# A change to a kernel

A Trainium2 kernel in Tile for eight cores. Each change is traced through the code before it is run; then its result is given, and at the end why.

## The inputs

From the reference program:

~~~python
D_MODEL = 1024
BATCH = 1
SEQ = 512
DEPTH = 1
MLA_HEADS = 8
MLA_Q_RANK = 384
MLA_KV_RANK = 256
MLA_NOPE = 64
MLA_ROPE = 32
MLA_V = 64
ROPE_BASE = 10000.0
DIFF_HEADS = 4
DIFF_D = 64
IN_SPLITS = (MLA_Q_RANK, MLA_KV_RANK, MLA_ROPE,
             2 * DIFF_HEADS * DIFF_D, 2 * DIFF_HEADS * DIFF_D, DIFF_HEADS * 2 * DIFF_D)
IN_WIDTH = sum(IN_SPLITS)
IN_OFFSETS = tuple(int(v) for v in np.cumsum(IN_SPLITS)[:-1])
REL_BUCKETS = 32
REL_MAX_DIST = 128
MEM_LEN = 256
MEM_HEADS = 4
MEM_HEAD_DIM = D_MODEL // MEM_HEADS
D_FF = 2816
Q_BLOCK = 128
ALPHA = (2.0 * DEPTH) ** 0.25
BETA = (8.0 * DEPTH) ** -0.25
LN_EPS = 1e-5
RMS_EPS = 1e-6
kernel_name = "hybrid_mla_diffattn_macaron_deepnorm"
~~~

The reference program's inputs, by name, type and shape, before any split over the cores:

~~~text
x: bfloat16 [1, 512, 1024]
mem: bfloat16 [1, 256, 1024]
rel_bias: bfloat16 [32, 8]
ffn1_w1: bfloat16 [1, 1024, 2816]
ffn1_w3: bfloat16 [1, 1024, 2816]
ffn1_w2: bfloat16 [1, 2816, 1024]
ln1_g: bfloat16 [1, 1024]
ln1_b: bfloat16 [1, 1024]
w_in: bfloat16 [1, 1024, 2208]
q_norm_g: bfloat16 [1, 384]
kv_norm_g: bfloat16 [1, 256]
w_q_b: bfloat16 [1, 384, 768]
w_kv_b: bfloat16 [1, 256, 1024]
lam_q1: bfloat16 [1, 64]
lam_k1: bfloat16 [1, 64]
lam_q2: bfloat16 [1, 64]
lam_k2: bfloat16 [1, 64]
diff_norm_g: bfloat16 [1, 128]
w_gate: bfloat16 [1, 1024, 2048]
b_gate: bfloat16 [1, 2048]
w_up_mla: bfloat16 [1, 512, 1024]
w_up_diff: bfloat16 [1, 512, 1024]
w_o: bfloat16 [1, 1024, 1024]
ln2_g: bfloat16 [1, 1024]
ln2_b: bfloat16 [1, 1024]
mem_w_q: bfloat16 [1, 1024, 1024]
mem_w_kv: bfloat16 [1, 1024, 2048]
mem_w_o: bfloat16 [1, 1024, 1024]
ln3_g: bfloat16 [1, 1024]
ln3_b: bfloat16 [1, 1024]
ffn2_w1: bfloat16 [1, 1024, 2816]
ffn2_w3: bfloat16 [1, 1024, 2816]
ffn2_w2: bfloat16 [1, 2816, 1024]
ln4_g: bfloat16 [1, 1024]
ln4_b: bfloat16 [1, 1024]
~~~

## The kernel

This version passes the check below.

~~~python
import math
import numpy as np
import concourse.bass as bass
from concourse import mybir
BF = mybir.dt.bfloat16
F16 = mybir.dt.float16
F32 = mybir.dt.float32
ALU = mybir.AluOpType
ACTF = mybir.ActivationFunctionType
AX = mybir.AxisListType
GROUPS = [list(range(8))]
SHARD = ("core_a", "core_b", "hbm")
ALPHA = 2.0 ** 0.25
NEG = -1e30
def input_shard_spec():
    return {
        "rel_bias": (None, SHARD),
        "ffn1_w1": (None, None, SHARD),
        "ffn1_w3": (None, None, SHARD),
        "ffn1_w2": (None, SHARD, None),
        "ffn2_w1": (None, None, SHARD),
        "ffn2_w3": (None, None, SHARD),
        "ffn2_w2": (None, SHARD, None),
        "w_gate": (None, None, SHARD),
        "b_gate": (None, SHARD),
        "w_q_b": (None, None, SHARD),
        "w_kv_b": (None, None, SHARD),
    }
def _bucket(n):
    n = np.maximum(n, 0)
    nf = np.maximum(n, 1).astype(np.float32)
    large = 16 + (np.log(nf / np.float32(16)) / np.float32(math.log(128 / 16)) * np.float32(16)).astype(np.int32)
    large = np.minimum(large, 31)
    return np.where(n < 16, n, large)
def _tables():
    p = np.arange(128)
    ident = np.eye(128, dtype=np.float32)
    same = (p[:, None] % 64 == p[None, :] % 64).astype(np.float32)
    avg = 0.5 * same
    dif = avg * np.where(p[:, None] < 64, 1.0, -1.0)
    anti = ident[::-1].copy()
    mask = np.where(p[:, None] >= p[None, :], 0.0, NEG)
    squares = np.concatenate([ident, avg, dif, anti, mask], axis=1).astype(np.float32)
    inv = 10000.0 ** (-np.arange(0, 32, 2, dtype=np.float32) / np.float32(32))
    ang = np.arange(512, dtype=np.float32)[:, None] * inv[None, :].astype(np.float32)
    cos, sin = np.cos(ang).astype(np.float32), np.sin(ang).astype(np.float32)
    sc = np.float32(96 ** -0.5)
    ropeq = np.concatenate([cos.T, cos.T, -sin.T, sin.T], axis=0) * sc
    ropek = np.concatenate([cos, cos, -sin, sin], axis=1)
    n = np.arange(640) * -1 + 511
    onehot = np.zeros((33, 640), np.float32)
    ok = n >= 0
    onehot[_bucket(n)[ok], np.nonzero(ok)[0]] = 1.0
    onehot[32, ~ok] = 1.0
    par = np.zeros((8, 128, 2), np.float32)
    for r in range(8):
        par[r, :, r % 2] = 0.5
    f = np.float32
    return squares.astype(f), ropeq.astype(f), ropek.astype(f), onehot.astype(f), par.astype(f)
def kernel(tc, ins, outs):
    nc = tc.nc
    out = outs[0]
    pe, dve, act, pool_e, sp = nc.tensor, nc.vector, nc.scalar, nc.gpsimd, nc.sync
    squares, ropeq, ropek, onehot, par = _tables()
    c_sq = nc.inline_tensor(squares, name="c_squares")
    c_rq = nc.inline_tensor(ropeq, name="c_ropeq")
    c_rk = nc.inline_tensor(ropek, name="c_ropek")
    c_oh = nc.inline_tensor(onehot, name="c_onehot")
    c_par = nc.inline_tensor(par, name="c_par")
    pid = sp.partition_id()
    def gate(dmas, after):
        for d in dmas:
            tc.add_manual_dep(d.ins, after.ins.name,
                              mybir.DependencyInfo(mybir.DependencyClass.Sync, mybir.DependencyReason.DATA), reason="prefetch window")
    with (
        tc.sbuf_pool(name="sb", bufs=1) as sb,
        tc.psum_pool(name="ps", bufs=1) as ps,
        tc.tile_pool(name="dr", bufs=1, space=bass.MemoryType.DRAM) as dr,
        tc.manual_schedule(),
    ):
        def st(name, shape, dt, tag=None):
            return sb.tile(shape, dt, name=name, tag=tag or name)
        def pt(name, shape, bank, dt=F32):
            return ps.tile(shape, dt, name=name, tag=f"bank{bank}")
        def kk(j):
            return j // 2 + 4 * (j % 2)
        warm = st("warm", [128, 512], BF)
        dve.memset(warm[:], 0.0)
        xs = st("xs", [128, 4, 1024], BF, tag="big_a")
        x_v = ins["x"][0].rearrange("(t p) d -> p t d", p=128)
        sqf = st("sqf", [128, 384], F32)
        def ffn_tiles(pfx):
            w13 = st(pfx + "_w13", [128, 8, 2, 352], BF, tag="w13")
            w2 = st(pfx + "_w2", [128, 3, 1024], BF, tag="w2")
            vs = [ins[f"{pfx}_w{i}"][0].rearrange("(k p) f -> p k f", p=128) for i in (1, 3)]
            return w13, w2, vs, ins[pfx + "_w2"][0]
        w13a, w2a, vs, v2 = ffn_tiles("ffn1")
        sp.dma_start(out=xs[:, :, 0:256], in_=x_v[:, :, 0:256])
        act.dma_start(out=sqf[:, 0:128], in_=c_sq[:, 0:128])
        for c in range(4):
            k0 = 2 * c
            sp.dma_start(out=w13a[:, k0:k0 + 2, 0, :], in_=vs[0][:, k0:k0 + 2, :])
            act.dma_start(out=w13a[:, k0:k0 + 2, 1, :], in_=vs[1][:, k0:k0 + 2, :])
            if c < 3:
                sp.dma_start(out=xs[:, :, 256 * c + 256:256 * c + 512], in_=x_v[:, :, 256 * c + 256:256 * c + 512])
        sp.dma_start(out=w2a[:, 0:2, :], in_=v2[0:256, :].rearrange("(k p) d -> p k d", p=128))
        sp.dma_start(out=w2a[0:96, 2, :], in_=v2[256:352, :])
        ohb = st("ohb", [33, 640], BF, tag="th0")
        pool_e.dma_start(out=ohb[:], in_=c_oh[:, :])
        relb = st("relb", [33, 1], BF)
        pool_e.memset(relb[:], NEG)
        pool_e.dma_start(out=relb[0:32, :], in_=ins["rel_bias"][:, :])
        pool_e.dma_start(out=sqf[:, 128:384], in_=c_sq[:, 128:384])
        jmb = st("jmb", [128, 256], BF)
        pool_e.dma_start(out=jmb[:], in_=c_sq[:, 384:640])
        gvec = st("gvec", [56, 128], BF)
        row = 0
        grow = {}
        for nm in ("ln1_g", "ln1_b", "ln2_g", "ln2_b", "ln3_g", "ln3_b", "q_norm_g", "kv_norm_g", "diff_norm_g", "b_gate"):
            n = ins[nm].shape[1] // 128
            pool_e.dma_start(out=gvec[row:row + n, :], in_=ins[nm][0].rearrange("(k p) -> k p", p=128))
            grow[nm] = row
            row += n
        lamv = st("lamv", [128, 4, 64], BF)
        for i, nm in enumerate(("lam_q1", "lam_k1", "lam_q2", "lam_k2")):
            pool_e.dma_start(out=lamv[:, i, :], in_=ins[nm][0:1, :].broadcast_to([128, 64]))
        mems = st("mems", [128, 2, 1024], BF, tag="wA")
        sp.dma_start(out=mems[:], in_=ins["mem"][0].rearrange("(t p) d -> p t d", p=128))
        wmk = st("wmk", [128, 8, 128], BF, tag="r1")
        wmv = st("wmv", [128, 8, 128], BF, tag="r2")
        wmkv_v = ins["mem_w_kv"][0].rearrange("(k p) f -> p k f", p=128)
        sp.dma_start(out=wmk[:], in_=wmkv_v[:, :, bass.ds(pid * 128, 128)])
        sp.dma_start(out=wmv[:], in_=wmkv_v[:, :, bass.ds(pid * 128 + 1024, 128)])
        gsb = st("gsb", [1, 640], BF, tag="th1")
        gdr = dr.tile([1, 640], BF, name="gdr")
        hank = st("hank", [128, 512], BF)
        g0 = gdr[:]
        def bias_table():
            for i in range(2):
                gps = pt(f"gps{i}", [1, 320], 6 + i)
                pe.matmul(gps[:], lhsT=relb[:], rhs=ohb[:, i * 320:(i + 1) * 320], start=True, stop=True)
                dve.tensor_copy(gsb[:, i * 320:(i + 1) * 320], gps[:])
            sp.dma_start(out=gdr[:], in_=gsb[:])
            base_loads()
        xown = st("xown", [128, 512], BF)
        x_rows = ins["x"][0, bass.ds(pid * 64, 64), :]
        winc = st("winc", [128, 8, 672], BF)
        win_v = ins["w_in"][0].rearrange("(k p) f -> p k f", p=128)
        wqk = st("wqk", [128, 8, 128], BF)
        wvd = st("wvd", [128, 8, 128], BF)
        wqb = st("wqb", [128, 3, 96], BF)
        wkvb = st("wkvb", [128, 2, 128], BF)
        rqt = st("rqt", [128, 512], F32)
        rkt = st("rkt", [128, 64], F32)
        part = st("part", [128, 2], F32)
        def base_loads():
            sp.dma_start(out=xown[0:64, :], in_=x_rows[:, 0:512])
            sp.dma_start(out=xown[64:128, :], in_=x_rows[:, 512:1024])
            for k0 in range(0, 8, 2):
                sp.dma_start(out=winc[:, k0:k0 + 2, :], in_=win_v[:, k0:k0 + 2, 0:672])
            sp.dma_start(out=hank[:], in_=bass.AP(tensor=g0.tensor, offset=g0.offset, ap=[[1, 128], [1, 512]]))
            sp.dma_start(out=rkt[64:128, :], in_=c_rk[bass.ds(pid * 64, 64), :])
            sp.dma_start(out=part[:], in_=c_par[bass.ds(pid, 1), :, :].rearrange("o p t -> (o p) t"))
            sp.dma_start(out=wqk[:, :, 0:64], in_=win_v[:, :, bass.ds(pid * 64 + 672, 64)])
            sp.dma_start(out=wqk[:, :, 64:128], in_=win_v[:, :, bass.ds(pid * 64 + 1184, 64)])
        paced = []
        def bulk(out_ap, in_ap, after=None, pace=True):
            d = sp.dma_start(out=out_ap, in_=in_ap)
            if pace and len(paced) >= 3:
                gate([d], paced[-3])
            if after is not None:
                gate([d], after)
            paced.append(d)
        idb = st("idb", [128, 128], BF)
        dve.tensor_copy(idb[:], sqf[:, 0:128])
        idh = st("idh", [128, 128], F16)
        dve.tensor_copy(idh[:], sqf[:, 0:128])
        a_hi = float(np.float16(ALPHA))
        a_lo = float(np.float16(ALPHA - a_hi))
        alh = st("alh", [128, 2, 128], F16)
        dve.tensor_scalar(out=alh[:, 0, :], in0=sqf[:, 0:128], scalar1=a_hi, scalar2=None, op0=ALU.mult)
        dve.tensor_scalar(out=alh[:, 1, :], in0=sqf[:, 0:128], scalar1=a_lo, scalar2=None, op0=ALU.mult)
        avg = sqf[:, 128:256]
        dif = sqf[:, 256:384]
        wps = pt("wps", [128, 512], 0)
        for i in range(5):
            pe.matmul(wps[:], lhsT=warm[:, 0:128], rhs=warm[:], start=True, stop=True)
        onesd = st("onesd", [128, 128], BF)
        pool_e.memset(onesd[:], 1.0 / 128)
        onesh = st("onesh", [128, 128], F16)
        pool_e.memset(onesh[:], 1.0)
        dq = st("dq", [128, 512], F16)
        dk = st("dk", [128, 512], F16)
        pool_e.memset(dq[64:128, :], 0.0)
        pool_e.memset(dk[64:128, :], 0.0)
        xT = st("xT", [128, 8, 512], BF, tag="big_b")
        def x_chunk(k):
            tp = pt(f"xtp{k}", [128, 4, 128], 6 + k % 2, BF)
            for t in range(4):
                pe.transpose(tp[:, t, :], xs[:, t, k * 128:(k + 1) * 128], idb[:])
            src = tp[:].rearrange("p t c -> p (t c)")
            if k % 2 == 0:
                dve.tensor_copy(xT[:, k, :], src)
            else:
                act.copy(xT[:, k, :], src)
        LANDED = ((0, 0, 256), (1, 0, 128), (1, 128, 256))
        HB = ((4, 1), (0, 4), (5, 3))
        PIECES = ((0, 256), (256, 128), (384, 128))
        def receivers(nm):
            return [st(f"{nm}rcv{q}", [128, 8, w], BF, tag=f"rcv{q}") for q, (_, w) in enumerate(PIECES)]
        MS = ((0, 128), (128, 128), (256, 96))
        def ffn(rhs, w13, w2, nm, cc, sems, rcv, before=None):
            hp = [[pt(f"{nm}h{m}{i}", [128, 512], 2 * m + i) for i in range(2)] for m in range(3)]
            for ks in (range(0, 4), range(4, 8)):
                order = [(k, m) for k in ks for m in range(3)] if ks[0] == 0 else [(k, m) for m in range(3) for k in ks]
                for k, m in order:
                    if before is not None:
                        before(k, m)
                    o, n = MS[m]
                    j = k if nm == "f1" else (4, 0, 1, 2, 3, 5, 6, 7)[k]
                    for i in range(2):
                        pe.matmul(hp[m][i][0:n, :], lhsT=w13[:, k if nm == "f1" else kk(j), i, o:o + n], rhs=rhs(j),
                                  start=k == 0, stop=k == 7)
            aT = st(nm + "aT", [128, 3, 512], BF, tag="aT")
            sl = st(nm + "sl", [128, 3, 512], BF, tag="sl")
            for m in range(3):
                n = MS[m][1]
                act.activation(sl[0:n, m, :], hp[m][0][0:n, :], ACTF.Silu)
                dve.tensor_tensor(out=aT[0:n, m, :], in0=hp[m][1][0:n, :], in1=sl[0:n, m, :], op=ALU.mult)
            outs_ = []
            for q, (c0, w) in enumerate(PIECES):
                snd = st(f"{nm}snd{q}", [128, 8, w], BF, tag=f"snd{q}")
                per = min(512 // w, 4)
                for g in range(0, 8 // per, 2):
                    ops = [pt(f"{nm}o{q}{g + e}", [128, per, w], (6, 7, 0, 1)[g + e] if q == 0 else ((2, 3), (6, 7))[q - 1][e]) for e in range(2)]
                    for ms in ((0, 1), (2,)):
                        for e, op in enumerate(ops):
                            for s in range(per):
                                t0 = (per * (g + e) + s) * 64
                                for m in ms:
                                    n = MS[m][1]
                                    for h in range(2):
                                        pe.matmul(op[h * 64:(h + 1) * 64, s, :], lhsT=aT[0:n, m, t0:t0 + 64],
                                                  rhs=w2[0:n, m, h * 512 + c0:h * 512 + c0 + w],
                                                  start=m == 0 and s == 0, stop=m == 2, skip_group_check=True)
                    for e, op in enumerate(ops):
                        dst = snd[:, per * (g + e):per * (g + e + 1), :]
                        if e == 0:
                            act.activation(dst, op[:], ACTF.Copy, scale=0.5)
                        else:
                            evac = dve.tensor_scalar(out=dst, in0=op[:], scalar1=0.5, scalar2=None, op0=ALU.mult)
                inc = cc.remote_dma_broadcast_einops(rcv[q][:], snd[:], remote_sem=sems[q], rearrange="R p S f -> S p R f")
                cc.wait_inc(sems[q], inc, acquire=[rcv[q][:]])
            return evac
        half = st("halfc", [128, 1], F32)
        pool_e.memset(half[:], -0.5)
        epsv = st("epsv", [128, 3], F32)
        pool_e.memset(epsv[:, 0:1], 0.0)
        pool_e.memset(epsv[:, 1:2], 1e-5)
        pool_e.memset(epsv[:, 2:3], 1e-6)
        warm_count = [0]
        def keep_warm(n):
            if n:
                wps = pt(f"wps{warm_count[0]}", [128, 512], 0)
                warm_count[0] += 1
                for _ in range(n):
                    pe.matmul(wps[:], lhsT=idb[:], rhs=warm[:], start=True, stop=True)
        def norm(ys, nm, fill=(lambda: None, lambda: None), cols=((0, 0, 256), (1, 0, 256))):
            n = len(cols)
            bs = st(f"{nm}bs", [128, n, 6], F32, tag=f"bs{n}")
            sp_ = pt(nm + "sps", [128, 2], 6)
            pe.matmul(sp_[:], lhsT=avg, rhs=epsv[:, 0:2], start=True, stop=False, skip_group_check=True)
            for i, (q, c0, c1) in enumerate(cols):
                dve.bn_stats(out=bs[:, i, :], in_=ys[q][:, c0:c1])
            mv = st(nm + "mv", [128, 2], F32, tag="mv")
            dve.bn_aggr(out=mv[:], in_=bs[:].rearrange("p a b -> p (a b)"))
            fill[0]()
            pe.matmul(sp_[:], lhsT=avg, rhs=mv[:], start=False, stop=True, skip_group_check=True)
            mp_ = pt(nm + "mps", [128, 1], 3)
            pe.matmul(mp_[:], lhsT=avg, rhs=mv[:, 0:1], start=True, stop=True)
            mean = mp_
            fill[1]()
            d2 = st(nm + "d2", [128, 1], F32, tag="d2")
            act.activation(d2[:], sp_[:, 0:1], ACTF.Square, bias=mv[:, 0:1], scale=-1.0)
            std = st(nm + "std", [128, 1], F32, tag="std")
            act.activation(std[:], sp_[:, 1:2], ACTF.Sqrt, bias=d2[:], scale=1.0)
            rstd = st(nm + "rstd", [128, 1], F32, tag="rstd")
            def finish():
                dve.reciprocal(out=rstd[:], in_=std[:])
            return mean, rstd, finish
        def table(func):
            wsil = st(f"tab{len(tabs)}", [128, 1], F32, tag="tab")
            tabs.append(0)
            act.activation(wsil[:], ones1[:], func)
        tabs = []
        ones1 = st("ones1", [128, 1], F32)
        pool_e.memset(ones1[:], 1.0)
        def ln_T(ys, nm, gi, bi, fill=None, **kw):
            mean, rstd, finish = norm(ys, nm, fill or (lambda: None, lambda: keep_warm(5)), **kw)
            finish()
            nmr = st(nm + "nmr", [128, 1], F32, tag="nmr")
            dve.scalar_tensor_tensor(out=nmr[:], in0=mean[:], scalar=-1.0, in1=rstd[:], op0=ALU.mult, op1=ALU.mult)
            xh = st(nm + "xh", [128, 512], F16, tag="xh")
            dve.tensor_scalar(out=xh[:, 0:256], in0=ys[0], scalar1=mean[:], scalar2=rstd[:], op0=ALU.subtract, op1=ALU.mult)
            act.activation(xh[:, 256:512], ys[1], ACTF.Identity, bias=nmr[:], scale=rstd[:])
            tps = [pt(nm + f"tp{i}", [128, n], bank, F16) for i, (n, bank) in enumerate(((256, 7), (128, 6), (64, 3), (64, 2)))]
            hT = st(nm + "hT", [128, 8, 64], F16)
            for b in range(3):
                pe.transpose(tps[b // 2][:, (b % 2) * 128:(b % 2) * 128 + 128], xh[:, b * 128:(b + 1) * 128], idh[:])
            for h in range(2):
                r = slice(h * 64, h * 64 + 64)
                pe.transpose(tps[2 + h][:], xh[r, 384:512], idh[r, r])
            gains = [gT[:, o:o + 8].rearrange("p (h b) -> p b h", h=2)[:, 0:2, :].rearrange("p b (h o) -> p b h o", o=1).broadcast_to([128, 2, 2, 64]) for o in (gi, bi)]
            hm = st(nm + "hm", [128, 2, 2, 64], F32, tag="hm")
            dve.tensor_tensor(out=hm[:], in0=tps[0][:].rearrange("p (b h t) -> p b h t", b=2, h=2), in1=gains[0], op=ALU.mult)
            dve.tensor_tensor(out=hT[:, 0:4, :].rearrange("p (b h) t -> p b h t", h=2), in0=hm[:], in1=gains[1], op=ALU.add)
            for j in (4, 7, 5, 6):
                k = kk(j)
                src, g, o = tps[(1, 1, 2, 3)[j - 4]][:, (j == 5) * 64:(j == 5) * 64 + 64], gT[:, gi + k:gi + k + 1], gT[:, bi + k:bi + k + 1]
                if j == 7:
                    dve.tensor_scalar(out=hT[:, j, :], in0=src, scalar1=g, scalar2=o, op0=ALU.mult, op1=ALU.add)
                else:
                    op = act.activation(hT[:, j, :], src, ACTF.Identity, bias=o, scale=g)
            hT_ops.append(op)
            if nm != "l1":
                keep_warm(3)
            return hT
        hT_ops = []
        def residual(yt, hT, start=True):
            for q in range(2):
                for b in (2 * q, 2 * q + 1):
                    for a in range(2):
                        for h in range(2):
                            pe.matmul(yt[q][h * 64:(h + 1) * 64, (b % 2) * 128:(b % 2) * 128 + 128],
                                      lhsT=hT[:, 2 * b + h, :], rhs=alh[:, a, :],
                                      start=start and b % 2 == 0 and a == 0, stop=False, skip_group_check=True)
        def reduce8(yt, rcv, pieces=range(len(PIECES)), start=False):
            for q in pieces:
                c0, w = PIECES[q]
                for r in range(8):
                    pe.matmul(yt[c0 // 256][:, c0 % 256:c0 % 256 + w], lhsT=idb[:], rhs=rcv[q][:, r, :], start=start and r == 0 and c0 % 256 == 0, stop=r == 7, skip_group_check=True)
        gT = st("gT", [128, 56], F32)
        bgh = st("bgh", [128, 2], F32)
        dgs = st("dgs", [128, 1], F32)
        lt = st("lt", [128, 2, 64], F32)
        ls = st("ls", [128, 2], F32)
        def side():
            gtp = pt("gtp", [128, 56], 7, BF)
            pe.transpose(gtp[:], gvec[:], idb[0:56, 0:56])
            dve.tensor_copy(gT[:], gtp[:])
            dve.tensor_scalar(out=dgs[:], in0=gT[:, grow["diff_norm_g"]:grow["diff_norm_g"] + 1], scalar1=0.4, scalar2=None, op0=ALU.mult)
            dve.tensor_scalar(out=bgh[:], in0=gT[:, 54:56], scalar1=0.5, scalar2=None, op0=ALU.mult)
            dve.tensor_tensor(out=lt[:, 0, :], in0=lamv[:, 0, :], in1=lamv[:, 1, :], op=ALU.mult)
            dve.tensor_tensor(out=lt[:, 1, :], in0=lamv[:, 2, :], in1=lamv[:, 3, :], op=ALU.mult)
            dve.tensor_reduce(out=ls[:], in_=lt[:], op=ALU.add, axis=AX.X)
        def x_ahead(k, m):
            if (k, m) == (3, 2):
                bias_table()
            if (k, m) == (4, 2):
                side()
            if m != 0:
                return
            for c in ((0, 1) if k == 0 else (k + 1, k + 2) if k in (1, 3, 5) else ()):
                x_chunk(c)
        rcv1 = receivers("f1")
        kvA = st("kvA", [128, 8, 512], F16, tag="big_a")
        hAt = st("hA", [128, 2, 8, 4, 64], F16, tag="wB")
        hA = [hAt[:, i] for i in range(2)]
        cA = st("cA", [128, 8, 6, 64], F16)
        def hAj(j):
            return hA[j // 4][:, :, j % 4, :]
        def send_h(cc, dst, hT, sems):
            for i, (j0, d) in enumerate(dst):
                n = d.shape[2]
                inc = cc.remote_dma_broadcast_einops(d.rearrange("p r j t -> p r (j t)"),
                                                     hT[:, j0:j0 + n, :].rearrange("p j t -> p (j t)"),
                                                     remote_sem=sems[i], repeat="R p f -> S p R f")
                cc.wait_inc(sems[i], inc, acquire=[d])
        with tc.collective(replica_groups=GROUPS, shared_outs=[r[:] for r in rcv1] + [hAt[:], cA[:], kvA[:]], sems=7) as cc:
            p_sent = ffn(lambda k: xT[:, k, :], w13a, w2a, "f1", cc, cc.sems[0:3], rcv1, before=x_ahead)
            jb = jmb[:, 0:128]
            mkb = jmb[:, 128:256]
            y1 = [pt(f"y1{q}", [128, 256], 4 + q)[:] for q in range(2)]
            for q in range(2):
                for a in range(2):
                    pe.matmul(y1[q], lhsT=alh[:, a, :], rhs=xown[:, q * 256:(q + 1) * 256], start=a == 0, stop=False, skip_group_check=True)
            mT = st("mT", [128, 8, 256], BF, tag="wg0")
            def mem_turn(bank, t, k0, n):
                tp = pt(f"mtp{bank}", [128, n, 128], bank, BF)
                for k in range(n):
                    pe.transpose(tp[:, k, :], mems[:, t, (k0 + k) * 128:(k0 + k + 1) * 128], idb[:])
                return mT[:, k0:k0 + n, t * 128:(t + 1) * 128], tp[:]
            mkv = st("mkv", [128, 512], F16)
            le = st("le", [128, 2], F32)
            table(ACTF.Sqrt)
            gate([sp.dma_start(out=wvd[:], in_=win_v[:, :, bass.ds((pid // 2) * 128 + 1696, 128)])], p_sent)
            gate([sp.dma_start(out=wqb[:], in_=ins["w_q_b"][0].rearrange("(k p) f -> p k f", p=128))], p_sent)
            gate([sp.dma_start(out=wkvb[:], in_=ins["w_kv_b"][0].rearrange("(k p) f -> p k f", p=128))], p_sent)
            gate([sp.dma_start(out=rqt[64:128, :], in_=c_rq[:, :])], p_sent)
            wgs = st("wgs", [128, 8, 256], BF)
            gate([sp.dma_start(out=wgs[:], in_=ins["w_gate"][0].rearrange("(k p) f -> p k f", p=128))], p_sent)
            wu = st("wu", [128, 8, 1024], BF, tag="wA")
            wu_v = [ins[nm][0].rearrange("(k p) f -> p k f", p=128) for nm in ("w_up_mla", "w_up_diff")]
            for k in range(2):
                bulk(wu[:, k, :], wu_v[0][:, k, :], p_sent, False)
            sq_v = {nm: ins[nm][0].rearrange("(k p) f -> p k f", p=128) for nm in ("w_o", "mem_w_q", "mem_w_o")}
            reduce8(y1, rcv1)
            late = [mem_turn(1, 1, 0, 4), mem_turn(0, 0, 0, 8)]
            def mem_evac():
                act.copy(*late[0])
                dve.tensor_copy(*late[1])
            def mem_rest():
                dve.tensor_copy(*mem_turn(2, 1, 4, 4))
                mem_ps.append(mem_values())
                mem_keys(range(4))
            def mem_values():
                mvp = pt("mvp", [128, 2, 128], 1)
                for t in range(2):
                    for k in range(8):
                        pe.matmul(mvp[:, t, :], lhsT=mT[:, k, t * 128:(t + 1) * 128], rhs=wmv[:, k, :], start=k == 0, stop=k == 7)
                return mvp
            mkp_ = []
            def mem_keys(ks):
                if not mkp_:
                    mkp_.append(pt("mkp", [128, 256], 0))
                mkp = mkp_[0]
                for k in ks:
                    pe.matmul(mkp[:], lhsT=wmk[:, k, :], rhs=mT[:, k, :], start=k == 0, stop=k == 7)
            mem_ps = []
            h1T = ln_T(y1, "l1", grow["ln1_g"], grow["ln1_b"], (mem_evac, mem_rest), cols=LANDED)
            mem_keys(range(4, 8))
            act.copy(mkv[:, 256:512], mem_ps[0][:].rearrange("p a b -> p (a b)"))
            act.copy(mkv[:, 0:256], mkp_[0][:])
            send_h(cc, ((0, hA[0]), (4, hA[1])), h1T, cc.sems[3:5])
            bulk(wu[:, 2, :], wu_v[0][:, 2, :], hT_ops[-1], False)
            cpa = pt("cpa", [128, 384], 2)
            cpb = pt("cpb", [128, 384], 3)
            for j in range(8):
                pe.matmul(cpa[0:64, 0:384], lhsT=h1T[:, j, :], rhs=winc[:, kk(j), 0:384], start=j == 0, stop=j == 7)
                pe.matmul(cpb[64:128, 0:288], lhsT=h1T[:, j, :], rhs=winc[:, kk(j), 384:672], start=j == 0, stop=j == 7)
            wq = st("wq", [128, 3, 128], F16)
            wk = st("wk", [128, 2, 128], F16)
            for b in range(3):
                g = gT[:, grow["q_norm_g"] + b:grow["q_norm_g"] + b + 1]
                dve.tensor_scalar(out=wq[:, b, 0:96], in0=wqb[:, b, :], scalar1=g, scalar2=None, op0=ALU.mult)
                dve.tensor_scalar(out=wq[:, b, 96:112], in0=wqb[:, b, 80:96], scalar1=g, scalar2=None, op0=ALU.mult)
                dve.tensor_scalar(out=wq[:, b, 112:128], in0=wqb[:, b, 64:80], scalar1=g, scalar2=None, op0=ALU.mult)
            for b in range(2):
                g = gT[:, grow["kv_norm_g"] + b:grow["kv_norm_g"] + b + 1]
                dve.tensor_scalar(out=wk[:, b, :], in0=wkvb[:, b, :], scalar1=g, scalar2=None, op0=ALU.mult)
            wkm = st("wkm", [128, 2, 128], F16)
            for b in range(2):
                for i in range(2):
                    dve.tensor_scalar(out=wkm[:, b, i * 64:i * 64 + 64], in0=wk[:, b, 64:128], scalar1=part[:, i:i + 1], scalar2=None, op0=ALU.mult)
            scr = st("scr", [128, 384], BF)
            ss = st("ss", [128, 1], F32)
            act.activation(scr[64:128, 0:256], cpb[64:128, 0:256], ACTF.Square, scale=256 ** -0.5, accum_out=ss[64:128, :])
            act.activation(scr[0:64, :], cpa[0:64, :], ACTF.Square, scale=384 ** -0.5, accum_out=ss[0:64, :])
            cstd = st("cstd", [128, 1], F32)
            act.activation(cstd[:], ss[:], ACTF.Sqrt, bias=epsv[:, 2:3], scale=1.0)
            cn = st("cn", [128, 384], F16)
            dve.memset(cn[64:128, 256:320], 0.0)
            kr1 = st("kr1", [128, 32], F32)
            kr2 = st("kr2", [128, 32], F32)
            dve.tensor_tensor(out=kr1[64:128, :], in0=cpb[64:128, 256:288], in1=rkt[64:128, 0:32], op=ALU.mult)
            dve.tensor_tensor(out=kr2[64:128, 0:16], in0=cpb[64:128, 272:288], in1=rkt[64:128, 32:48], op=ALU.mult)
            dve.tensor_tensor(out=kr2[64:128, 16:32], in0=cpb[64:128, 256:272], in1=rkt[64:128, 48:64], op=ALU.mult)
            for i in range(2):
                pool_e.tensor_tensor(out=cn[64:128, 320 + 32 * i:352 + 32 * i], in0=kr1[64:128, :], in1=kr2[64:128, :], op=ALU.add)
            rc = st("rc", [128, 1], F32)
            dve.reciprocal(out=rc[:], in_=cstd[:])
            dve.tensor_scalar(out=cn[0:64, 0:384], in0=cpa[0:64, 0:384], scalar1=rc[0:64, :], scalar2=None, op0=ALU.mult)
            act.activation(cn[64:128, 0:256], cpb[64:128, 0:256], ACTF.Copy, scale=rc[64:128, :])
            act.activation(le[:], ls[:], ACTF.Exp)
            keep_warm(2)
            qps = pt("qps", [128, 512], 6)
            kps = pt("kps", [128, 512], 7)
            def diff_qk(js):
                for j in js:
                    pe.matmul(qps[0:64, :], lhsT=wqk[:, kk(j), 0:64], rhs=hAj(j), start=j == 0, stop=j == 7)
                    pe.matmul(kps[64:128, :], lhsT=wqk[:, kk(j), 64:128], rhs=hAj(j), start=j == 0, stop=j == 7)
            diff_qk(range(0, 5))
            ctp = pt("ctp", [128, 3, 128], 1, F16)
            for b in range(3):
                pe.transpose(ctp[:, b, :], cn[:, b * 128:(b + 1) * 128], idh[:])
            cT = st("cT", [128, 384], F16)
            c_sent = dve.tensor_copy(cT[:], ctp[:].rearrange("p a b -> p (a b)"))
            inc = cc.remote_dma_broadcast_einops(cA[:].rearrange("p r j t -> p r (j t)"), cT[:],
                                                 remote_sem=cc.sems[5], repeat="R p f -> S p R f")
            cc.wait_inc(cc.sems[5], inc, acquire=[cA[:]])
            inc = cc.remote_dma_broadcast_einops(kvA[:], mkv[:], remote_sem=cc.sems[6], repeat="R p f -> S p R f")
            cc.wait_inc(cc.sems[6], inc, acquire=[kvA[:]])
        nlam = st("nlam", [128, 1], F32)
        dve.scalar_tensor_tensor(out=nlam[:], in0=le[:, 1:2], scalar=-0.2, in1=le[:, 0:1], op0=ALU.add, op1=ALU.subtract)
        g4 = st("g4", [128, 2, 512], BF)
        for k in range(3, 8):
            bulk(wu[:, k, :], wu_v[k // 4][:, k % 4, :], c_sent)
        wo = st("wo", [128, 8, 1024], BF, tag="wg0")
        for k in range(6):
            bulk(wo[:, k, :], sq_v["w_o"][:, k, :])
        wmq = st("wmq", [128, 8, 1024], BF, tag="wg1")
        w13b, w2b, vs, v2 = ffn_tiles("ffn2")
        g_sent_ = []
        def load_ffn2():
            for i in range(2):
                for k0 in range(0, 8, 2):
                    bulk(w13b[:, k0:k0 + 2, i, :], vs[i][:, k0:k0 + 2, :], g_sent_[0], False)
            bulk(w2b[:, 0:2, :], v2[0:256, :].rearrange("(k p) d -> p k d", p=128), g_sent_[0], False)
            bulk(w2b[0:96, 2, :], v2[256:352, :], g_sent_[0], False)
        S_BANKS = (4, 5, 0)
        class Unit:
            def __init__(self, n_, nm, i, qT, kT, vv, extra, dst, obank):
                self.idx, self.nm, self.i, self.qT, self.kT, self.vv, self.extra, self.dst, self.obank = n_, nm + str(i), i, qT, kT, vv, extra, dst, obank
                self.n = (i + 1) * 128
            def scores(self):
                i, n = self.i, self.n
                self.s = pt(self.nm + "s", [128, 512], S_BANKS[self.idx % 3])
                pe.matmul(self.s[:, 0:n], lhsT=self.qT[:, i * 128:(i + 1) * 128], rhs=self.kT[:, 0:n], start=True, stop=False, skip_group_check=True)
                self.extra(self.s, i, n)
            def peak(self):
                n = self.n
                self.m = st(self.nm + "nm", [128, 1], F32, tag=f"nm{self.idx % 3}")
                dve.tensor_reduce(out=self.m[:], in_=self.s[:, 0:n], op=ALU.max, axis=AX.X, negate=True)
            def soft(self):
                n = self.n
                self.p = st(self.nm + "p", [128, 512], F16, tag=f"p{self.idx % 3}")
                self.l = st(self.nm + "l", [128, 1], F32, tag=f"l{self.idx % 3}")
                act.activation(self.p[:, 0:n], self.s[:, 0:n], ACTF.Exp, bias=self.m[:], scale=1.0, accum_out=self.l[:])
            def rescale(self):
                rl = st(self.nm + "rl", [128, 1], F32, tag=f"rl{self.idx % 2}")
                dve.reciprocal(out=rl[:], in_=self.l[:])
                self.dg = st(self.nm + "dg", [128, 128], F16, tag=f"dg{self.idx % 2}")
                dve.tensor_scalar(out=self.dg[:], in0=idh[:], scalar1=rl[:], scalar2=None, op0=ALU.mult)
            def turn(self):
                self.tp = pt(self.nm + "tp", [128, 512], 6 + self.idx % 2)
                for b in range(self.i + 1):
                    pe.matmul(self.tp[:, b * 128:(b + 1) * 128], lhsT=self.p[:, b * 128:(b + 1) * 128], rhs=self.dg[:], start=True, stop=True)
            def flip(self):
                self.pT = st(self.nm + "pT", [128, 512], F16, tag=f"pT{self.idx % 2}")
                if self.i == 2 and self.idx >= 4:
                    act.copy(self.pT[:, 0:self.n], self.tp[:, 0:self.n])
                else:
                    dve.tensor_copy(self.pT[:, 0:self.n], self.tp[:, 0:self.n])
            def out(self):
                i = self.i
                op = pt(self.nm + "o", [128, 128], self.obank)
                for b in range(i + 1):
                    pe.matmul(op[:], lhsT=self.vv[:, b, :], rhs=self.pT[:, b * 128:(b + 1) * 128], start=b == 0, stop=b == i)
                o_ops.append(act.copy(self.dst[:, 2 * i:2 * i + 2, :].rearrange("p s t -> p (s t)"), op[:]))
        o_ops = []
        diff_qk(range(5, 8))
        act.activation(dq[0:64, :], qps[0:64, :], ACTF.Copy, scale=0.125)
        dve.tensor_copy(dk[0:64, :], kps[64:128, :])
        vps = pt("vps", [128, 4, 128], 1)
        def values(ts):
            for t in ts:
                for j in range(8):
                    for h in range(2):
                        pe.matmul(vps[h * 64:(h + 1) * 64, t, :], lhsT=hA[j // 4][:, 2 * t + h, j % 4, :], rhs=wvd[:, kk(j), :], start=j == 0, stop=j == 7)
        values((0, 1))
        vD = st("vD", [128, 4, 128], F16)
        oD = st("oD", [128, 8, 64], F16)
        rD = st("rD", [128, 8, 64], F16)
        oM = st("oM", [128, 8, 64], F16)
        rM = st("rM", [128, 8, 64], F16)
        mq = st("mq", [128, 512], F16)
        mk = st("mk", [128, 512], F16)
        vM = st("vM", [128, 4, 128], F16)
        def diff_bias(sp_, i, n):
            pe.matmul(sp_[:, 0:n], lhsT=jb, rhs=hank[:, 512 - n:512], start=False, stop=True, skip_group_check=True)
        def causal(sp_, i, n):
            pe.matmul(sp_[:, i * 128:n], lhsT=idb[:], rhs=mkb, start=False, stop=True, skip_group_check=True)
        def mla_qk():
            pool_e.tensor_copy(mk[64:128, :].rearrange("p (r t) -> p r t", r=8), cA[64:128, :, 5, :])
            qp = pt("qp", [128, 512], 2)
            for b in range(3):
                pe.matmul(qp[:], lhsT=wq[:, b, :], rhs=cA[:, :, 2 * b, :], start=b == 0, stop=b == 2)
            U[0].rescale()
            U[0].turn()
            kp = pt("kp", [128, 512], 3)
            for b in range(2):
                pe.matmul(kp[:], lhsT=wk[:, b, :], rhs=cA[:, :, 2 * b + 1, :], start=b == 0, stop=b == 1)
            return qp, kp
        def mla_v():
            vmp = pt("vmp", [128, 4, 128], 1)
            for t in range(4):
                for b in range(2):
                    for h in range(2):
                        pe.matmul(vmp[h * 64:(h + 1) * 64, t, :], lhsT=cA[:, 2 * t + h, 2 * b + 1, :], rhs=wkm[:, b, :], start=b == 0, stop=b == 1)
            return vmp
        units = [Unit(e, "d", i, dq, dk, vD, diff_bias, oD, 3) for e, i in enumerate((3, 2, 1, 0))]
        units += [Unit(4 + e, "m", i, mq, mk, vM, causal, oM, (1, 1, 1, 2)[e]) for e, i in enumerate((3, 2, 1, 0))]
        od = st("od", [128, 4, 64], F32)
        hBt = st("hB", [128, 4096], F16, tag="winc")
        hB = {}
        for j0, n in HB:
            hB[j0] = hBt[:, j0 * 512:(j0 + n) * 512].rearrange("p (r j t) -> p r j t", r=8, j=n)
        def hBj(j):
            j0 = 0 if j < 4 else 4 if j == 4 else 5
            return hB[j0][:, :, j - j0, :]
        rcv2 = receivers("f2")
        rG = st("rG", [128, 2, 8, 64], F16)
        oA = st("oA", [128, 2, 8, 256], BF, tag="big_b")
        with tc.collective(replica_groups=GROUPS, shared_outs=[rD[:], rM[:], hBt[:], oA[:], rG[:]] + [r[:] for r in rcv2], sems=13) as cc:
            U = units
            N = len(U)
            for e in range(3):
                U[e].scores()
                if e < 2:
                    U[e].peak()
                    U[e].soft()
            values((2, 3))
            sG = st("sG", [128, 2, 8, 64], F16)
            gps_ = {}
            g_ops = []
            todo = [(g, j) for g in range(2) for j in range(8)]
            def gate_part(n):
                for _ in range(n):
                    g, j = todo.pop(0)
                    if j == 0:
                        gps_[g] = pt(f"gate{g}", [128, 512], 2 + g)
                    pe.matmul(gps_[g][:], lhsT=wgs[:, kk(j), g * 128:(g + 1) * 128], rhs=hAj(j), start=j == 0, stop=j == 7)
                    if j == 7:
                        g_ops.append(act.activation(sG[:, g], gps_[g][:].rearrange("p (r t) -> p r t", r=8), ACTF.Tanh, bias=bgh[:, g:g + 1], scale=0.5))
                    if j == 7 and g == 1:
                        send_gate(1)
            def send_gate(g):
                g_sem = cc.sems[(11, 9)[g]]
                inc = cc.remote_dma_broadcast_einops(rG[:, g], sG[:, g], remote_sem=g_sem, rearrange="R p S f -> S p R f")
                cc.wait_inc(g_sem, inc, acquire=[rG[:, g]])
            qp, kp = mla_qk()
            act.copy(vD[:], vps[:])
            for t in range(N + 1):
                if 0 < t < N:
                    U[t].turn()
                if t == 0:
                    act.copy(mk[0:64, :], kp[0:64, :])
                if t + 2 < N:
                    U[t + 2].peak()
                    U[t + 2].soft()
                if t + 1 < N:
                    U[t + 1].rescale()
                if t < N:
                    U[t].flip()
                if t == 0:
                    dve.tensor_tensor(out=mq[64:128, :], in0=qp[64:128, :], in1=rqt[64:128, :], op=ALU.mult)
                    act.activation(mq[0:64, :], qp[0:64, :], ACTF.Copy, scale=96 ** -0.5)
                    vmp = mla_v()
                if t == 1:
                    act.copy(vM[:], vmp[:])
                if t == N:
                    dve.scalar_tensor_tensor(out=od[:], in0=rD[:, 1::2, :], scalar=nlam[:], in1=rD[:, 0::2, :], op0=ALU.mult, op1=ALU.add)
                if t == 7:
                    gate_part(1)
                if t >= 1:
                    U[t - 1].out()
                if t + 3 < N:
                    U[t + 3].scores()
                if 1 <= t <= 6:
                    gate_part(2 if t < 6 else 1)
                if t >= 1:
                    if t - 1 in (3, 7):
                        r, o, i = (rD, oD, 0) if t - 1 == 3 else (rM, oM, 1)
                        inc = cc.remote_dma_broadcast_einops(r[:], o[:], remote_sem=cc.sems[i], rearrange="R p S f -> S p R f")
                        cc.wait_inc(cc.sems[i], inc, acquire=[r[:]])
                        if i == 0:
                            send_gate(0)
            osq = st("osq", [128, 256], BF)
            act.activation(osq[:], od[:].rearrange("p a b -> p (a b)"), ACTF.Square)
            gate_part(2)
            oss = pt("oss", [128, 2], 4)
            for a in range(2):
                pe.matmul(oss[:, a:a + 1], lhsT=osq[:, a * 128:(a + 1) * 128], rhs=onesd[:, 0:1], start=True, stop=True)
            ove = st("ove", [128, 2], F32)
            dve.tensor_scalar(out=ove[:], in0=oss[:], scalar1=1e-6, scalar2=None, op0=ALU.add)
            ors = st("ors", [128, 2], F32)
            pool_e.tensor_tensor(out=ors[:], in0=ove[:], in1=half[:].broadcast_to([128, 2]), op=ALU.pow)
            gate_part(2)
            g_sent = g_ops[-1]
            g_sent_.append(g_sent)
            bulk(wo[:, 6:8, :], sq_v["w_o"][:, 6:8, :], o_ops[-1], False)
            wmo = st("wmo", [128, 8, 1024], BF, tag="wB")
            for w, nm in ((wmq, "mem_w_q"), (wmo, "mem_w_o")):
                for k in range(0, 8, 2):
                    bulk(w[:, k:k + 2, :], sq_v[nm][:, k:k + 2, :], g_sent, False)
            load_ffn2()
            for i, nm in enumerate(("ln4_g", "ln4_b")):
                for h in range(2):
                    sp.dma_start(out=g4[h * 64:(h + 1) * 64, i, :], in_=ins[nm][0:1, h * 512:(h + 1) * 512].broadcast_to([64, 512]))
            y2 = [pt(f"y2{q}", [128, 256], 4 + q)[:] for q in range(2)]
            omp = st("omp", [128, 4, 64], F16)
            dve.tensor_tensor(out=omp[:], in0=rM[:, 0::2, :], in1=rM[:, 1::2, :], op=ALU.add)
            odg = st("odg", [128, 2, 128], F16)
            orb = pt("orb", [128, 256], 2)
            odn = st("odn", [128, 4, 64], F16)
            def diff_norm():
                for a in range(2):
                    dve.tensor_scalar(out=odg[:, a, :], in0=idh[:], scalar1=ors[:, a:a + 1], scalar2=None, op0=ALU.mult)
                    pe.matmul(orb[:, a * 128:(a + 1) * 128], lhsT=onesh[:], rhs=odg[:, a, :], start=True, stop=True)
                dve.scalar_tensor_tensor(out=odn[:].rearrange("p a b -> p (a b)"), in0=od[:].rearrange("p a b -> p (a b)"), scalar=dgs[:],
                                         in1=orb[:], op0=ALU.mult, op1=ALU.mult)
            def project(yt, zT, w, pairs):
                for j, q in pairs:
                    for h in range(2):
                        pe.matmul(yt[q][h * 64:(h + 1) * 64, :], lhsT=zT[:, j, :],
                                  rhs=w[:, j, h * 512 + q * 256:h * 512 + q * 256 + 256],
                                  start=False, stop=j == 7, skip_group_check=True)
            def up(i, src, between=lambda: None):
                yps = []
                for q in range(2):
                    yp = pt(f"up{i}{q}", [128, 4, 64], (6, 1, 7, 0)[2 * i + q])
                    for m in range(q, 8, 2):
                        for b in range(4):
                            pe.matmul(yp[:, m // 2, :], lhsT=wu[:, 4 * i + b, m * 128:(m + 1) * 128], rhs=src[:, b, :], start=b == 0, stop=b == 3)
                    yps.append(yp)
                    if q == 0:
                        between()
                return yps
            def gated(i, yps, z, q):
                dve.scalar_tensor_tensor(out=z[:, q::2, :], in0=rG[:, q, 4 * i:4 * i + 4, :],
                                         scalar=1.0, in1=yps[q][:], op0=ALU.add, op1=ALU.mult)
            z0, z = [st(nm, [128, 8, 64], F16) for nm in ("z0", "z1")]
            u0 = up(0, omp, diff_norm)
            u1 = up(1, odn)
            residual(y2, h1T)
            for q in range(2):
                gated(0, u0, z0, q)
                gated(1, u1, z, q)
                s_ = slice(q, 8, 2)
                dve.tensor_tensor(out=z[:, s_, :], in0=z0[:, s_, :], in1=z[:, s_, :], op=ALU.add)
            project(y2, z, wo, [(j, q) for j in (0, 2, 4, 6) for q in range(2)] + [(j, q) for q in range(2) for j in (1, 3, 5, 7)])
            table(ACTF.Sqrt)
            h2T = ln_T(y2, "l2", grow["ln2_g"], grow["ln2_b"])
            table(ACTF.Exp)
            mqT = st("mqT", [128, 8, 64], F16)
            mqp = [pt(f"mqp{g}", [128, 4, 64], 2 + g) for g in range(2)]
            y3 = [pt(f"y3{q}", [128, 256], 4 + q)[:] for q in range(2)]
            mnm = st("mnm", [128, 2], F32)
            mp = st("mp", [128, 2, 256], F16)
            ml = st("ml", [128, 2], F32)
            mrl = st("mrl", [128, 2], F32)
            mpT = st("mpT", [128, 2, 2, 128], F16)
            moT = st("moT", [128, 8, 64], F16)
            dg = [st(f"mdg{a}", [128, 128], F16) for a in range(2)]
            rb = st("mrb", [128, 2, 128], F32, tag="hm")
            def mem_scores(a):
                msp = pt(f"msp{a}", [128, 256], (1, 0)[a])
                for c in range(2):
                    for h in range(2):
                        m = 2 * (2 * a + h) + c
                        pe.matmul(msp[h * 64:(h + 1) * 64, :], lhsT=mqT[:, m, :], rhs=kvA[:, m, 0:256], start=c == 0, stop=c == 1)
                dve.tensor_reduce(out=mnm[:, a:a + 1], in_=msp[:], op=ALU.max, axis=AX.X, negate=True)
                act.activation(mp[:, a, :], msp[:], ACTF.Exp, bias=mnm[:, a:a + 1], scale=1.0, accum_out=ml[:, a:a + 1])
            for g in range(2):
                for ms, js in [((0, 1, 2, 3), range(0, 4)), ((0, 1, 2, 3), range(4, 8))] if g == 0 else [((4, 5), range(8)), ((6, 7), range(8))]:
                    if ms[0] == 6:
                        mem_scores(0)
                    for m in ms:
                        for j in js:
                            pe.matmul(mqp[g][:, m % 4, :], lhsT=wmq[:, kk(j), m * 128:(m + 1) * 128], rhs=h2T[:, j, :],
                                      start=j == 0 and m % 4 == 0, stop=j == 7, skip_group_check=True)
                dve.tensor_scalar(out=mqT[:, 4 * g:4 * g + 4, :], in0=mqp[g][:], scalar1=1.0 / 16, scalar2=None, op0=ALU.mult)
            def mem_turn(a):
                mtp = pt(f"mtp_{a}", [128, 2, 128], 2 + a)
                for c in range(2):
                    pe.matmul(mtp[:, c, :], lhsT=mp[:, a, c * 128:(c + 1) * 128], rhs=idh[:], start=True, stop=True)
                act.copy(mpT[:, a, :, :], mtp[:])
                dve.reciprocal(out=mrl[:, a:a + 1], in_=ml[:, a:a + 1])
                dve.tensor_scalar(out=dg[a][:], in0=idh[:], scalar1=mrl[:, a:a + 1], scalar2=None, op0=ALU.mult)
            def rowsum(a):
                mrp = pt(f"mrp{a}", [128, 128], (1, 0)[a])
                pe.matmul(mrp[:], lhsT=onesh[:], rhs=dg[a][:], start=True, stop=True)
                act.copy(rb[:, a, :], mrp[:])
            def mem_out(a):
                mop = pt(f"mop{a}", [128, 4, 64], 6 + a)
                if a == 0:
                    rowsum(a)
                for m in range(4 * a, 4 * a + 4):
                    hd = m // 2
                    for c in range(2):
                        pe.matmul(mop[:, m % 4, :], lhsT=kvA[:, m, 256 + c * 128:256 + (c + 1) * 128],
                                  rhs=mpT[:, a, c, (hd % 2) * 64:(hd % 2) * 64 + 64], start=c == 0, stop=c == 1)
                if a == 1:
                    rowsum(a)
                dve.tensor_tensor(out=moT[:, 4 * a:4 * a + 4, :].rearrange("p (h c) t -> p h c t", c=2), in0=mop[:].rearrange("p (h c) t -> p h c t", c=2),
                                  in1=rb[:, a, :].rearrange("p (h o t) -> p h o t", h=2, o=1).broadcast_to([128, 2, 2, 64]), op=ALU.mult)
            mem_turn(0)
            mem_scores(1)
            mem_out(0)
            residual(y3, h2T)
            mem_turn(1)
            project(y3, moT, wmo, [(0, q) for q in range(2)])
            mem_out(1)
            project(y3, moT, wmo, [(j, q) for j in (1, 2, 3) for q in range(2)] + [(j, q) for q in range(2) for j in range(4, 8)])
            table(ACTF.Sqrt)
            h3T = ln_T(y3, "l3", grow["ln3_g"], grow["ln3_b"])
            table(ACTF.Silu)
            send_h(cc, [(j0, hB[j0]) for j0, _ in HB], h3T, cc.sems[2:4] + cc.sems[10:11])
            keep_warm(2)
            ffn(hBj, w13b, w2b, "f2", cc, cc.sems[4:7], rcv2)
            table(ACTF.Sqrt)
            y4 = [pt(f"y4{q}", [128, 256], 4 + q)[:] for q in range(2)]
            xo = st("xo", [128, 512], F32)
            xo3 = st("xo3", [128, 512], BF)
            reduce8(y4, rcv2, (0, 1), True)
            residual(y4, h3T, False)
            reduce8(y4, rcv2, (2,))
            mean, rstd, finish = norm(y4, "l4", cols=LANDED)
            for i, (o, n) in enumerate(((0, 128), (128, 128), (256, 256))):
                q, c, s = o // 256, slice(o % 256, o % 256 + n), slice(o, o + n)
                dve.scalar_tensor_tensor(out=xo[:, s], in0=y4[q][:, c], scalar=mean[:], in1=g4[:, 0, s], op0=ALU.subtract, op1=ALU.mult)
                if i == 0:
                    finish()
                dve.scalar_tensor_tensor(out=xo3[:, s], in0=xo[:, s], scalar=rstd[:], in1=g4[:, 1, s], op0=ALU.mult, op1=ALU.add)
                o_sem = cc.sems[(7, 12, 8)[i]]
                inc = cc.remote_dma_broadcast_einops(oA[:, q, :, c], xo3[:, s], remote_sem=o_sem, repeat="R p f -> S p R f")
                cc.wait_inc(o_sem, inc, acquire=[oA[:, q, :, c]])
        ov = out[0].rearrange("(r t) (h q c) -> h q t r c", r=8, h=2, q=2)
        for q in range(2):
            sp.dma_start(out=ov[0, q], in_=oA[0:64, q])
            act.dma_start(out=ov[1, q], in_=oA[64:128, q])
~~~

## The check

Each version is built for the chip and then run in the instruction-level simulator with its race detector on. The run must end, and the outputs must be finite and agree with the reference within bounds. A version can fail by a data race, a semaphore race, a deadlock, NaN or inf, wrong values, a read of memory that it has not written, or a refusal by the build. The simulator fills memory that was never written with NaN and refuses most reads of bytes that still belong to an earlier tile. Tile gives a tile its slot at its first write; tiles of one tag take their slots in the order in which the code first writes them, while other ready work may be reordered; a deadlock over slots is found when the kernel is built. The race detector takes semaphore waits and drains, with what follows from them, as order. Queue order serves between TensorE's matmuls and transposes, except in the row-tile case below; on another engine it does not order a compute instruction's write after an earlier compute instruction's read, whatever the distance. It also counts as data races, when nothing orders them, two engines on one PSUM bank and 32-partition quadrant, reads included; two matmuls from different row tiles of one tiling mode into one bank and quadrant; and two Pool instructions in which different Q7 cores both read or both write the same 16 partitions, the cores being counted from each operand's start partition. A wait on an engine's compute instruction covers its earlier compute instructions. Most reads of SBUF or PSUM bytes last written under another tensor's name are refused, padding included.

## Change 1, to the kernel above

~~~diff
--- before.py
+++ after.py
@@ -2,6 +2,7 @@
 import numpy as np
 import concourse.bass as bass
 from concourse import mybir
+from concourse.replica_groups import get_dma_mask_from_physical, logical_to_physical_core_id
 BF = mybir.dt.bfloat16
 F16 = mybir.dt.float16
 F32 = mybir.dt.float32
@@ -378,6 +379,8 @@
                 cc.wait_inc(sems[i], inc, acquire=[d])
         with tc.collective(replica_groups=GROUPS, shared_outs=[r[:] for r in rcv1] + [hAt[:], cA[:], kvA[:]], sems=7) as cc:
             p_sent = ffn(lambda k: xT[:, k, :], w13a, w2a, "f1", cc, cc.sems[0:3], rcv1, before=x_ahead)
+            oA = st("oA", [128, 2, 8, 256], BF, tag="big_b")
+            pool_e.memset(oA[:], 0.0)
             jb = jmb[:, 0:128]
             mkb = jmb[:, 128:256]
             y1 = [pt(f"y1{q}", [128, 256], 4 + q)[:] for q in range(2)]
@@ -600,7 +603,6 @@
             return hB[j0][:, :, j - j0, :]
         rcv2 = receivers("f2")
         rG = st("rG", [128, 2, 8, 64], F16)
-        oA = st("oA", [128, 2, 8, 256], BF, tag="big_b")
         with tc.collective(replica_groups=GROUPS, shared_outs=[rD[:], rM[:], hBt[:], oA[:], rG[:]] + [r[:] for r in rcv2], sems=13) as cc:
             U = units
             N = len(U)
@@ -806,15 +808,23 @@
             residual(y4, h3T, False)
             reduce8(y4, rcv2, (2,))
             mean, rstd, finish = norm(y4, "l4", cols=LANDED)
+            o_parts = []
             for i, (o, n) in enumerate(((0, 128), (128, 128), (256, 256))):
                 q, c, s = o // 256, slice(o % 256, o % 256 + n), slice(o, o + n)
                 dve.scalar_tensor_tensor(out=xo[:, s], in0=y4[q][:, c], scalar=mean[:], in1=g4[:, 0, s], op0=ALU.subtract, op1=ALU.mult)
                 if i == 0:
                     finish()
                 dve.scalar_tensor_tensor(out=xo3[:, s], in0=xo[:, s], scalar=rstd[:], in1=g4[:, 1, s], op0=ALU.mult, op1=ALU.add)
-                o_sem = cc.sems[(7, 12, 8)[i]]
-                inc = cc.remote_dma_broadcast_einops(oA[:, q, :, c], xo3[:, s], remote_sem=o_sem, repeat="R p f -> S p R f")
-                cc.wait_inc(o_sem, inc, acquire=[oA[:, q, :, c]])
+                o_parts.append((oA[:, q, :, c], xo3[:, s], cc.sems[(7, 12, 8)[i]]))
+            for arm in tc.SwitchCoreId([mybir.EngineType.Pool]):
+                me = arm.logical % 8
+                cores = [logical_to_physical_core_id(arm.logical - me + r, arm.node_id_4, trn_type="TRN2") for r in range(8)]
+                masks = [get_dma_mask_from_physical(c, cores[0]) for c in cores]
+                for dst, src, sem in o_parts:
+                    cc.remote_dma(dst[:, me, :], src, remote_sem=sem, pid=cores[0] % 8, routing_id=arm.pa.rid, dma_engine_mask=masks[me])
+                if me == 0:
+                    for dst, src, sem in o_parts:
+                        cc.wait_inc(sem, sum(bin(k).count("1") for k in masks), acquire=[dst])
         ov = out[0].rearrange("(r t) (h q c) -> h q t r c", r=8, h=2, q=2)
         for q in range(2):
             sp.dma_start(out=ov[0, q], in_=oA[0:64, q])
~~~

### Trace

1. Hunks in diff order.
   - Import: `get_dma_mask_from_physical` and `logical_to_physical_core_id` are brought in.
   - First collective: `oA`, tag `big_b`, [128, 2, 8, 256] BF, is declared after the first `ffn` call, followed by `pool_e.memset(oA[:], 0.0)`.
   - The old `oA` declaration before the second collective goes; `oA[:]` stays in its `shared_outs`.
   - Tail: three broadcasts and three waits, on sems 7, 12 and 8, become a list `o_parts`. A per-core switch on Pool then has each core send its own slice with `cc.remote_dma` to `cores[0]`, and only `me == 0` waits.

2. Slot of `oA`. Tag `big_b` has one slot. The earlier tile is `xT`, [128, 8, 512] BF, 8192 bytes per partition; `oA` is 2·8·256·2 = 8192 bytes. Does the memset overwrite `xT` while it is still read? `xT` is read only by the first `ffn`, through `lambda k: xT[:, k, :]`, and the memset is written after that call, so the release of `xT` depends on those matmuls. The wait points forward only. Space does not grow.

3. Could that memset stall Pool into a cycle? On Pool it follows the three `remote_dma_broadcast_einops` of `ffn` and whatever waits are placed there. It needs the PE reads of `xT`, which precede the `aT` activations and therefore the sends. Nothing that feeds those reads comes later on Pool. No cycle closes through it.

4. Legality of the memset. Pool writes SBUF, BF, 128 partitions, each Q7 core on its own 16 partitions. No other Pool instruction touches `oA` before the tail. The operand is legal.

5. Memset against remote writes into core 0. Core 7 writes `oA[:, q, 7, c]` in core 0's SBUF; core 0's memset must come first. `oA[:]` is listed in `shared_outs` of the second collective, entered after the memset is traced. Core 7's data also depends on earlier exchanges in that same collective, which need core 0's `rD`, `hBt` and `rcv2` sends. Those sends come long after the memset on core 0's Pool queue. The printed lines do not show how the collective forms its ready signal, but the listing of `oA` is what puts the earlier write before it.

6. Run the tail loop.
   - i=0: o=0, n=128, q=0, c=0:128, sem 7.
   - i=1: o=128, n=128, q=0, c=128:256, sem 12.
   - i=2: o=256, n=256, q=1, c=0:256, sem 8.

   `dst` for i=0 is [128, 8, 128], and `dst[:, me, :]` is [128, 128]; `xo3[:, 0:128]` is [128, 128]. For i=2 both are [128, 256]. The shapes agree. `xo3` is written by VectorE before the switch is traced, so the sends carry a tracked read of it.

7. Destinations by core.
   - me=0: slot 0 of core 0.
   - me=3: slot 3 of core 0.
   - me=7: slot 7 of core 0.

   The eight slots are disjoint, so no two senders meet. The layout matches the old broadcast, where R ran over the sender, and `ov` still reads r from dimension 2.

8. Semaphore count. The sender `me` passes `dma_engine_mask=masks[me]`, the mask from `cores[me]` to `cores[0]`. Core 0 waits for `sum(bin(k).count("1") for k in masks)`. If each set engine adds one, the eight contributions sum to exactly that value, and no smaller set of completions reaches it. The Trainium skill's page "DMA: Bandwidth & Descriptors" says each participating engine's last descriptor is a +1 that lands after its data. It also warns that SWDGE posts from all sixteen engines, but the explicit mask is a remote form whose definition is left out. Sems 7, 12 and 8 are separate and each carries one part, so different parts cannot fill each other's count.

9. Do the other cores keep a wait without increments? For me=1..7 the wait is skipped by `if me == 0`, and nobody raises their copies of sems 7, 12 and 8. No wait is left hanging. `masks` is computed on every arm from the same `cores`, with `cores[0]` the physical id of the logical base `arm.logical - me`, so sender and receiver agree on the counts. The routing values `arm.pa.rid` and `cores[0] % 8` depend on library code that is left out.

10. Reads of `oA` at the end, on core 0. `sp.dma_start(out=ov[0, q], in_=oA[0:64, q])` and the `act` pair cover all r and c. The acquires cover q=0 c 0:128, q=0 c 128:256 and q=1 c 0:256, so every byte is acquired by a wait in arm 0 before the read. Core 0 writes the full, right output.

11. The same reads on core 3. The four final DMAs stand outside the switch, so they run on every core. Which writes reached core 3's `oA`? The memset reached all of it. Its own `remote_dma` goes to `pid=cores[0] % 8`, that is, to core 0, not to core 3. No other core addresses core 3. So its `oA` is zero in every slot, its own slot 3 included, and `ov[h, q]` receives zeros for all 512 rows and 1024 columns. The bytes were written under the name `oA`, so no unwritten read and no NaN arises.

12. Did the earlier code leave core 3 right? Its `repeat="R p f -> S p R f"` broadcast filled all eight slots on every core, and each core's `out` was the full result. `input_shard_spec` names only inputs; no printed line shards `out` or says that only core 0's copy counts. The comparison code itself is left out. The check text says "the outputs must be finite and agree with the reference", which zeros on seven cores do not do, though they are finite.

13. Weighing. Slot order, shapes, semaphore sums and acquires on core 0 close on the printed lines; routing and mask details remain in unseen helpers. The fault that holds on every schedule is that cores 1 to 7 store the memset's zeros to `out`. If every core's copy is compared, the values should be wrong while finite. The version would pass only if the comparison reads core 0 alone, which no line settles. The forecast is wrong values, with real doubt over which copies are compared.

Verdict before the run: it gives wrong values (chance of passing: 42 in 100).

### Result

The version passed the check.

## Why change 1 passed

A near version read memory that it had not written, or went out of bounds:

~~~text
concourse.bass_interp.WorkerFailure: Worker process crashed during simulation: 2 (exit code 1), 3 (exit code 1), 5 (exit code 1), 6 (exit code 1), 7 (exit code 1), 8 (exit code 1)
Worker 2 raised RuntimeError: Attempt to read data for sbuf tensor oA_810 (id: 103) accessed memory that's potentially conflicting with
- xT_190 (line 83, id: 37)
(The other workers' errors are in this exception's `raised`, and on stderr.)
~~~

From that version to this one:

~~~diff
--- before.py
+++ after.py
@@ -380,4 +380,6 @@
         with tc.collective(replica_groups=GROUPS, shared_outs=[r[:] for r in rcv1] + [hAt[:], cA[:], kvA[:]], sems=7) as cc:
             p_sent = ffn(lambda k: xT[:, k, :], w13a, w2a, "f1", cc, cc.sems[0:3], rcv1, before=x_ahead)
+            oA = st("oA", [128, 2, 8, 256], BF, tag="big_b")
+            pool_e.memset(oA[:], 0.0)
             jb = jmb[:, 0:128]
             mkb = jmb[:, 128:256]
@@ -602,5 +604,4 @@
         rcv2 = receivers("f2")
         rG = st("rG", [128, 2, 8, 64], F16)
-        oA = st("oA", [128, 2, 8, 256], BF, tag="big_b")
         with tc.collective(replica_groups=GROUPS, shared_outs=[rD[:], rM[:], hBt[:], oA[:], rG[:]] + [r[:] for r in rcv2], sems=13) as cc:
             U = units
~~~

The easiest place to break is the final read. The four closing DMAs, such as `sp.dma_start(out=ov[0, q], in_=oA[0:64, q])`, run on every core, but `cc.remote_dma(dst[:, me, :], ... pid=cores[0] % 8 ...)` fills only core 0's `oA`.

On core 0 the eight slots are disjoint. `cc.wait_inc(sem, sum(bin(k).count("1") for k in masks), acquire=[dst])` makes the later reads wait for the announced count. Where the arms announce different totals on one semaphore, the join pads the other arms up to the largest, so cores 1 to 7 do not hang.

On those cores `pool_e.memset(oA[:], 0.0)` is the only write to `oA`. The near version lacks it, and worker 2 stopped because its read of `oA_810` conflicts with `xT_190`, the earlier tile of tag `big_b`. The rule, from the check text and the message, is that most reads of bytes last written under another tile's name are refused. In the kernel before the change the broadcast into all cores wrote every slot.

The memset follows the `ffn` call that reads `xT`. It also precedes the second collective, which lists `oA[:]` in `shared_outs`, so it stands ahead of the remote writes.

Cores 1 to 7 therefore store zeros. The pass implies that their copies do not decide the comparison; no printed line says so.

On a chip. No chip run of this version is shown, and a pass in the simulator leaves that open.

The trace in hindsight. Steps 12 and 13 went wrong. Step 12 took "the outputs must be finite and agree with the reference" to cover every core's `out`, and step 13 ranked zeros on seven cores as a fault certain on every schedule, after conceding that the comparison was not shown.

The printed code hinted the other way, without settling it. All senders name `cores[0]`, only `if me == 0` acquires, and the memset gives the remaining cores defined bytes to store. Together these gather one result on core 0, and step 11 already had the fact that makes the other cores' reads legal.

Step 9 reached the right end by an incomplete reason. Skipping `wait_inc` in an arm is not what spares cores 1 to 7: reads after the join wait for the largest total over the arms, and the join pads the others. Its "nobody raises their copies" overlooks that padding. Step 10's "a wait in arm 0" and step 3's waits on Pool have the same slip, since `wait_inc` executes nothing by default and makes later accesses of the acquired buffers wait.

To carry over. When a broadcast becomes a send to one core, check that each other core still writes, under the tile's own name, every byte that its unconditional reads touch, and treat whose output is compared as a separate question.
